# A change to a kernel

A Trainium2 kernel in Tile for eight cores. Each change is traced through the code before it is run; then its result is given, and at the end why.

## The inputs

From the reference program:

~~~python
D_MODEL = 2048
BATCH = 1
SEQ = 256
DEPTH = 2
HEAD_DIM = 64
N_Q_HEADS = 16
N_KV_HEADS = 4
GQA_GROUP = N_Q_HEADS // N_KV_HEADS
ATTN_WIDTH = N_Q_HEADS * HEAD_DIM
KV_WIDTH = N_KV_HEADS * HEAD_DIM
WINDOW = 128
BLOCK = 128
SSM_WIDTH = D_MODEL // 2
SSM_GROUP_CH = 16
SSM_GROUPS = SSM_WIDTH // SSM_GROUP_CH
SSM_STATE = 64
DT_MIN = 1e-3
DT_MAX = 1e-1
D_FF = -(-8 * D_MODEL // (3 * 256)) * 256
OFF_Q = 0
OFF_K = OFF_Q + ATTN_WIDTH
OFF_V = OFF_K + KV_WIDTH
OFF_U = OFF_V + KV_WIDTH
OFF_G = OFF_U + SSM_WIDTH
IN_WIDTH = OFF_G + 2 * D_MODEL
RMS_EPS = 1e-6
kernel_name = "hybrid_swa_sink_s5_gated_block"
~~~

The reference program's inputs, by name, type and shape, before any split over the cores:

~~~text
x: bfloat16 [1, 256, 2048]
norm_mix_g: bfloat16 [2, 2048]
w_in: bfloat16 [2, 2048, 6656]
gate_bias: bfloat16 [2, 4096]
q_norm_g: bfloat16 [2, 64]
k_norm_g: bfloat16 [2, 64]
attn_sinks: bfloat16 [2, 16]
ssm_lambda_re: bfloat16 [2, 64, 64]
ssm_lambda_im: bfloat16 [2, 64, 64]
ssm_log_dt: bfloat16 [2, 64]
ssm_b_re: bfloat16 [2, 64, 64, 16]
ssm_b_im: bfloat16 [2, 64, 64, 16]
ssm_c_re: bfloat16 [2, 64, 16, 64]
ssm_c_im: bfloat16 [2, 64, 16, 64]
ssm_d: bfloat16 [2, 1024]
ssm_glu_w: bfloat16 [2, 1024, 1024]
ssm_glu_b: bfloat16 [2, 1024]
w_attn_branch: bfloat16 [2, 1024, 2048]
w_ssm_branch: bfloat16 [2, 1024, 2048]
w_out: bfloat16 [2, 2048, 2048]
norm_ffn_g: bfloat16 [2, 2048]
w_ffn_in: bfloat16 [2, 2048, 11264]
w_ffn_out: bfloat16 [2, 5632, 2048]
~~~

## The kernel

This version passes the check below. Parts that the changes do not touch are left out, as marked.

~~~python
import contextlib
import math
import numpy as np
import ml_dtypes
import concourse.bass as bass
from concourse import mybir
F32 = mybir.dt.float32
BF = mybir.dt.bfloat16
HF = mybir.dt.float16
I32 = mybir.dt.int32
ALU = mybir.AluOpType
AF = mybir.ActivationFunctionType
AX = mybir.AxisListType
ALL8 = ("core_a", "core_b", "hbm")
GROUPS = [list(range(8))]
EPS = 1e-6
INV2PI = 1.0 / (2.0 * math.pi)
TWO_PI = 6.2831850
PI_ = 3.1415925
MAGIC = 12582912.0
NEG = -1e30
FF = 704
RS = 2 * 0.703952253
RK = RS * RS
RC = 0.703952253 * 2.38924456 / RS
DFF = 5632
def input_shard_spec():
    return {
        "x": (None, None, ALL8),
        "norm_mix_g": (None, ALL8),
# ... lines 31 to 43 left out
        "w_ssm_branch": (None, None, ALL8),
        "w_out": (None, None, ALL8),
        "w_ffn_out": (None, ALL8, None),
    }
def _consts():
    p = np.arange(128)
    t = np.arange(256)
    tv = np.broadcast_to(np.arange(128, dtype=np.float32), (128, 128))
    tm = np.broadcast_to((np.arange(128) > 0).astype(np.float32), (128, 128))
    rowmask = (p[:, None] // 32 == np.arange(4)[None]).astype(np.float32)
    parity = ((p[:, None] // 16) % 2 == np.arange(2)[None]).astype(np.float32)
    dist = (p[:, None] - (t[None] - 128)).astype(np.float32)
    valid = (dist >= 0) & (dist < 128)
    mask = np.where(valid, 0.0, NEG).astype(np.float32)
    ident = np.eye(128, dtype=np.float32)
    cm = (p[None, :] // 32 == np.arange(4)[:, None]).astype(np.float32).reshape(1, 512)
    c1 = np.concatenate([ident, tv, tm, rowmask, parity], axis=1)
    c2 = np.concatenate([np.broadcast_to(cm, (128, 512))], axis=1)
    c3 = np.concatenate([dist, mask], axis=1)
    h = np.arange(1, 17, dtype=np.float32)
    slopes = -np.exp2(-8.0 * h / 16).astype(np.float32).reshape(8, 2)
    return c1.astype(ml_dtypes.bfloat16), c2.astype(ml_dtypes.bfloat16), c3.astype(ml_dtypes.bfloat16), slopes
def kernel(tc, ins, outs):
    nc = tc.nc
    V, S, G, PE, SY = nc.vector, nc.scalar, nc.gpsimd, nc.tensor, nc.sync
    out = outs[0]
    c1, c2, c3, csl = _consts()
    d_1 = nc.inline_tensor(c1, name="c_one")
    d_2 = nc.inline_tensor(c2, name="c_two")
    d_3 = nc.inline_tensor(c3, name="c_three")
    d_sl = nc.inline_tensor(csl, name="c_slopes")
    N1, N2 = c1.shape[1], c2.shape[1]
    es = contextlib.ExitStack()
    with es:
        cpool = es.enter_context(tc.tile_pool(name="const", bufs=1))
        wpool = es.enter_context(tc.tile_pool(name="wts", bufs=1))
        apool = es.enter_context(tc.tile_pool(name="acts", bufs=1))
        ps_mm = es.enter_context(tc.psum_pool(name="psmm", bufs=5))
        ps_sm = es.enter_context(tc.psum_pool(name="pssm", bufs=3))
        pid = SY.partition_id()
        def ct(shape, dt, name):
            return cpool.tile(shape, dt, name=name)
        def at(shape, dt, tag, bufs):
            return apool.tile(shape, dt, name=tag, tag=tag, bufs=bufs)
        def mmps():
            return ps_mm.tile([128, 512], F32, name="mm", tag="mm")
        def smps(shape, dt):
            return ps_sm.tile(shape, dt, name="sm", tag="sm")
        xb_in = at([128, 2, 256], BF, "tg0", 1)
        SY.dma_start(out=xb_in[:], in_=ins["x"][0].rearrange("(h p) c -> p h c", p=128))
        warm = ct([128, 1], F32, "warm")
        V.memset(warm[:], 0.0)
        gn = ct([128, 2, 2, 2], BF, "gn")
        SY.dma_start(out=gn[:, 0], in_=ins["norm_mix_g"][:, :].rearrange("l (f p) -> p l f", p=128))
        SY.dma_start(out=gn[:, 1], in_=ins["norm_ffn_g"][:, :].rearrange("l (f p) -> p l f", p=128))
        cbt = ct([128, N1], BF, "cbt")
        SY.dma_start(out=cbt[:], in_=d_1[:, :])
        ident = cbt[:, 0:128]
        ident16 = ct([128, 128], HF, "ident16")
        V.tensor_copy(ident16[:], ident)
        ident32 = ct([128, 128], F32, "ident32")
        V.tensor_copy(ident32[:], ident)
        tv, tm = cbt[:, 128:256], cbt[:, 256:384]
        rowmask, parity = cbt[:, 384:388], cbt[:, 388:390]
        W = [dict(), dict()]
        wq = []
        DEPTH_Q = 3
        def wdma(dst, src):
            i = SY.dma_start(out=dst, in_=src)
            if len(wq) >= DEPTH_Q:
                tc.add_manual_dep(i.ins, wq[-DEPTH_Q].ins.name,
                                  mybir.DependencyInfo(mybir.DependencyClass.Sync, mybir.DependencyReason.DATA),
                                  reason="weight queue depth")
            wq.append(i)
        def kload(dst, src, step):
            for k in range(0, dst.shape[1], step):
                wdma(dst[:, k:k + step], src[:, k:k + step])
        def win(l):
            return ins["w_in"][l].rearrange("(k p) c -> p k c", p=128)
        def load_uv(l):
            wA = W[l]["A"] = wpool.tile([128, 16, 192], BF, name="wA")
            for ks in (slice(0, 8), slice(8, 16)):
                kload(wA[:, ks, 0:128], win(l)[:, ks, bass.ds(pid * 128 + 1536, 128)], 4)
                kload(wA[:, ks, 128:192], win(l)[:, ks, bass.ds((pid // 2) * 64 + 1280, 64)], 8)
        def load_qk(l):
            wQ = W[l]["Q"] = wpool.tile([128, 16, 192], BF, name="wQ")
            for ks in (slice(0, 8), slice(8, 16)):
                kload(wQ[:, ks, 0:128], win(l)[:, ks, bass.ds(pid * 128, 128)], 4)
                kload(wQ[:, ks, 128:192], win(l)[:, ks, bass.ds((pid // 2) * 64 + 1024, 64)], 8)
        def load_glu(l):
            gl = W[l]["glu"] = wpool.tile([128, 8, 128], BF, name="wglu")
            kload(gl[:], ins["ssm_glu_w"][l].rearrange("(k p) c -> p k c", p=128), 4)
        def load_gates(l):
            wG = W[l]["G"] = wpool.tile([128, 16, 512], BF, name="wG")
            for ks in (slice(0, 4), slice(4, 8), slice(8, 12), slice(12, 16)):
                for a in range(2):
                    kload(wG[:, ks, a * 256:a * 256 + 256], win(l)[:, ks, bass.ds(pid * 256 + 2560 + 2048 * a, 256)], 4)
        def load_branch(l):
            for nm, src in (("ab", "w_attn_branch"), ("sb", "w_ssm_branch")):
                t = W[l][nm] = wpool.tile([128, 8, 256], BF, name="w" + nm)
                kload(t[:], ins[src][l].rearrange("(k p) c -> p k c", p=128), 4)
            t = W[l]["out"] = wpool.tile([128, 16, 256], BF, name="wout")
            kload(t[:], ins["w_out"][l].rearrange("(k p) c -> p k c", p=128), 4)
        def load_ffn(l):
            wf = ins["w_ffn_in"][l].rearrange("(k p) c -> p k c", p=128)
            ch = W[l]["f"] = [[], [], []]
            for gi, (c0, cw, step) in enumerate(((0, 256, 4), (256, 384, 4))):
                for q in range(2):
                    t = wpool.tile([128, 8, 2, cw], BF, name=f"wf{gi}{q}")
# ... lines 153 to 159 left out
            t = W[l]["f5"] = wpool.tile([128, 16, 128], BF, name="wf5")
# ... lines 161 to 166 left out
            for k0, kn in ((0, 2), (2, 2), (4, 1)):
                t = wpool.tile([128, kn, 2048], BF, name=f"wfo{k0}")
# ... lines 169 to 180 left out
        S.dma_start(out=lam[:, 0], in_=ins["ssm_lambda_re"][:, :, :].rearrange("l (j g) p -> (g p) l j", g=2))
        S.dma_start(out=lam[:, 1], in_=ins["ssm_lambda_im"][:, :, :].rearrange("l (j g) p -> (g p) l j", g=2))
# ... lines 183 to 190 left out
        S.dma_start(out=bb_in[:, 0], in_=ins["ssm_b_re"][:, :, :, :].rearrange("l (j g) p h -> (g p) l j h", g=2))
        S.dma_start(out=bb_in[:, 1], in_=ins["ssm_b_im"][:, :, :, :].rearrange("l (j g) p h -> (g p) l j h", g=2))
        cc_in = ct([128, 2, 2, 64], BF, "cc_in")
        G.dma_start(out=cc_in[:, 0], in_=ins["ssm_c_re"][:, :, :, :].rearrange("l g h p -> (g h) l p"))
        G.dma_start(out=cc_in[:, 1], in_=ins["ssm_c_im"][:, :, :, :].rearrange("l g h p -> (g h) l p"))
# ... lines 196 to 198 left out
        for h in range(2):
# ... lines 200 to 202 left out
            V.tensor_copy(xT[h][:], tp[:])
        def bcast(stream, dst, src, **kw):
            with tc.collective(replica_groups=GROUPS, shared_outs=[dst], sems=1, stream=stream) as cc:
                inc = cc.remote_dma_broadcast_einops(dst, src, remote_sem=cc.sems[0], **kw)
                cc.wait_inc(cc.sems[0], inc if isinstance(inc, int) else 16, acquire=[dst])
        EV = {}
        LOCK = set()
        CAP = {"mm": 5, "sm": 3}
        PEND = []
        def R(eng, dur, need=(), lat=0.13, acq=None, rel=None, lock=None, unlock=None, also=None):
            return dict(eng=eng, dur=dur, need=need, lat=lat, acq=acq or {}, rel=rel or {}, lock=lock, unlock=unlock,
                        also=also or {})
        def SET(ev, lat=0.0):
            PEND.append((ev, lat))
        def drive(tasks):
            free = dict(pe=0.0, v=0.0, a=0.0)
            live = []
            for prio, g in tasks:
                live.append(dict(g=g, prio=prio, t=0.0, y=next(g)))
            while live:
                cands = []
                for a in live:
                    y = a["y"]
                    if any(e not in EV for e in y["need"]) or y["lock"] in LOCK:
                        continue
                    if any(CAP[c] < n for c, n in y["acq"].items()):
                        continue
                    if y["eng"] is None:
                        cands.append((-1.0, a))
                        continue
                    cands.append((max([a["t"] + y["lat"], free[y["eng"]]] + [EV[e] for e in y["need"]]), a))
                assert cands, [(a["prio"], a["y"]) for a in live]
                first = min(c[0] for c in cands)
                start, a = min((c for c in cands if c[0] <= first + 0.25), key=lambda c: (c[1]["prio"], c[0]))
                y = a["y"]
                if y["lock"]:
                    LOCK.add(y["lock"])
                for c, n in y["acq"].items():
                    CAP[c] -= n
                try:
                    a["y"] = next(a["g"])
                except StopIteration:
                    live.remove(a)
                end = a["t"]
                if y["eng"] is not None:
                    end = a["t"] = free[y["eng"]] = start + y["dur"]
                    for e, d in y["also"].items():
                        free[e] = max(free[e], start) + d
                for ev, lat in PEND:
                    EV[ev] = end + lat
                PEND.clear()
                for c, n in y["rel"].items():
                    CAP[c] += n
                if y["unlock"]:
                    LOCK.discard(y["unlock"])
        XG, XL, SS = {}, {}, {}
        def send_all(h, sends):
            dsts = [(at([128, 8, n], dt, f"{tag}{h}", 1), src) for (tag, n, dt), src in sends]
            XG[h], SS[h], XL[h] = dsts[0][0], dsts[1][0], dsts[-1][0]
            with tc.collective(replica_groups=GROUPS, shared_outs=[d[:] for d, _ in dsts], sems=len(dsts),
                               stream=f"x{h}") as cc:
                for sem, (dst, src) in zip(cc.sems, dsts):
                    cc.remote_dma_broadcast_einops(dst[:], src, remote_sem=sem, repeat="R p c -> S p R c")
                    cc.wait_inc(sem, 16, acquire=[dst[:]])
                return cc.last_trigger.ins
        def send_x(h, which, l, key=None):
# ... lines 269 to 274 left out
            S.activation(sq[:], xT[h][:], AF.Square)
            yield R("pe", 0.1, acq=dict(sm=1))
            ps = smps([128, 1], F32)
            for f in range(2):
                PE.matmul(ps[:], sq[:, f], ones32[:], start=(f == 0), stop=(f == 1))
            sp = at([128, 1], F32, f"sp{h}", 1)
            yield R("v", 0.1, rel=dict(sm=1))
            V.tensor_scalar(sp[:], ps[:], 1.0 / (2048.0 * RK), EPS / (8.0 * RK), ALU.mult, ALU.add)
            lo = None
# ... lines 284 to 291 left out
            send_all(h, sends)
            if key is not None:
                base = -0.7 if which == 0 else -0.3
                SET(("X",) + key, base + 3.2)
                SET(("SS",) + key, base + 4.0)
                if which == 0:
                    SET(("XL",) + key, 5.0)
        def rsqrt(x, n, tag):
            y = at([128, n], F32, tag, 2)
# ... lines 301 to 308 left out
            for z, c in ((xm, RC), (xn, 1.5)):
                if n == 1:
                    V.scalar_tensor_tensor(t[:], y[:], z[:], y[:], ALU.mult, ALU.mult)
                else:
                    V.tensor_tensor(t[:], y[:], y[:], ALU.mult)
                    V.tensor_tensor(t[:], t[:], z[:], ALU.mult)
                V.scalar_tensor_tensor(y[:], t[:], c, y[:], ALU.add, ALU.mult)
            return y
        def xk(x, k):
            return x[:, k // 2, (k % 2) * 128:(k % 2) * 128 + 128]
        es.enter_context(tc.manual_schedule(engines={mybir.EngineType.PE, mybir.EngineType.DVE, mybir.EngineType.Activation}))
        P = [dict(), dict()]
        lamf = ct([128, 3, 2, 4], F32, "lamf")
# ... lines 322 to 324 left out
        def pt(name):
            return ct([128, 8], F32, name)
        dtt, mag, f0, sn, sh = pt("dtt"), pt("mag"), pt("f0"), pt("sn"), pt("sh")
        t0, t1, t2, t3, fr, fi = pt("t0"), pt("t1"), pt("t2"), pt("t3"), pt("fr"), pt("fi")
# ... lines 329 to 341 left out
        for h in range(2):
            ps = smps([128, 1], F32)
            for f in range(2):
                PE.matmul(ps[:], sqs[h][:, f], ones32[:], start=(f == 0), stop=(f == 1))
            sps.append(at([128, 1], F32, f"sp{h}", 1))
            V.tensor_scalar(sps[h][:], ps[:], 1.0 / (2048.0 * RK), EPS / (8.0 * RK), ALU.mult, ALU.add)
        V.tensor_scalar(t1[:], t1[:], INV2PI, None, ALU.mult)
        for h in range(2):
            los.append(at([128, 2, 128], HF, f"lo{h}", 1))
        V.tensor_scalar(t2[:], t1[:], MAGIC, MAGIC, ALU.add, ALU.subtract)
        for f in range(2):
            V.scalar_tensor_tensor(los[0][:, f], xT[0][:, f], gk[:, f:f + 1], pays[0][:, f], ALU.mult, ALU.subtract)
        V.tensor_tensor(f0[:], t1[:], t2[:], ALU.subtract)
        for f in range(2):
            V.scalar_tensor_tensor(los[1][:, f], xT[1][:, f], gk[:, f:f + 1], pays[1][:, f], ALU.mult, ALU.subtract)
        for h in range(2):
            last = send_all(h, [(("xg", 256, HF), pays[h][:].rearrange("p f t -> p (f t)")), (("ssg", 1, F32), sps[h][:]),
                                (("big", 256, HF), los[h][:].rearrange("p f t -> p (f t)"))])
        def late():
            return tc.issue_after(last)
        cb2 = ct([128, N2], BF, "cb2")
        SY.dma_start(out=cb2[:], in_=d_2[:, :])
        cmask = cb2[:, 0:512].rearrange("p (j c) -> p j c", j=4)
        cb3 = at([128, 512], BF, "wscan", 1)
        SY.dma_start(out=cb3[:], in_=d_3[:, :])
        dist, maskb = cb3[:, 0:256], cb3[:, 256:512]
        pv = ct([128, 4, 2], BF, "pv")
        SY.dma_start(out=pv[:, 0], in_=ins["ssm_d"][:, :].rearrange("l c -> c l"))
        SY.dma_start(out=pv[:, 1], in_=ins["ssm_glu_b"][:, :].rearrange("l c -> c l"))
        for g in range(2):
            SY.dma_start(out=pv[64 * g:64 * g + 64, 2], in_=ins["q_norm_g"][:, :].rearrange("l d -> d l"))
            SY.dma_start(out=pv[64 * g:64 * g + 64, 3], in_=ins["k_norm_g"][:, :].rearrange("l d -> d l"))
        sk = ct([128, 2, 2], BF, "sk")
        SY.dma_start(out=sk[:], in_=ins["attn_sinks"][:, :].unsqueeze(0).to_broadcast([128, 2, 2]))
        gbias = ct([128, 2, 2, 2], BF, "gbias")
        for l in range(2):
            for a in range(2):
                SY.dma_start(out=gbias[:, l, a],
                             in_=ins["gate_bias"][l, bass.ds(pid * 256 + 2048 * a, 256)].rearrange("(f p) -> p f", p=128))
        gbh = ct([128, 2, 2, 2], F32, "gbh")
        slope = ct([128, 2], F32, "slope")
        SY.dma_start(out=slope[:], in_=d_sl[bass.ds(pid, 1), :].to_broadcast([128, 2]))
        load_qk(0)
        load_glu(0)
# ... lines 386 to 388 left out
        mc, ms_ = pt("mc"), pt("ms128")
        def frac(dst, tmp, src):
            G.tensor_scalar(tmp, src, MAGIC, MAGIC, ALU.add, ALU.subtract)
            G.tensor_tensor(dst, src, tmp, ALU.subtract)
        def rot128():
            G.tensor_scalar(t1[:], f0[:], 128.0, None, ALU.mult)
            frac(t1[:], t2[:], t1[:])
            S.activation(ms_[:], t1[:], AF.Sin, scale=TWO_PI)
            S.activation(mc[:], t1[:], AF.Sin, scale=PI_)
            G.tensor_tensor(mc[:], mc[:], mc[:], ALU.mult)
            G.tensor_scalar(mc[:], mc[:], -2.0, 1.0, ALU.mult, ALU.add)
            G.tensor_tensor(mc[:], mc[:], mag[:], ALU.mult)
            G.tensor_tensor(ms_[:], ms_[:], mag[:], ALU.mult)
        def tables(l):
            E = (V, G)[l]
            F = at([128, 4, 128], F32, ("m1", "s")[l], 1)
            N = at([128, 4, 128], F32, ("m2", "fsrc")[l], 1)
            E.tensor_tensor(F[:], tv.unsqueeze(1).to_broadcast([128, 4, 128]),
                            f0[:, 4 * l:4 * l + 4].unsqueeze(2).to_broadcast([128, 4, 128]), ALU.mult)
            E.tensor_scalar(N[:], F[:], MAGIC, MAGIC, ALU.add, ALU.subtract)
            E.tensor_tensor(F[:], F[:], N[:], ALU.subtract)
            sinT = ct([128, 4, 128], BF, f"sinT{l}")
            cosT = ct([128, 4, 128], BF, f"cosT{l}")
            S.activation(N[:], F[:], AF.Sin, scale=PI_)
            S.activation(sinT[:], F[:], AF.Sin, scale=TWO_PI)
            S.activation(N[:], N[:], AF.Square)
            E.tensor_scalar(cosT[:], N[:], -2.0, 1.0, ALU.mult, ALU.add)
            P[l]["sin"], P[l]["cos"] = sinT, cosT
        def coeffs():
            S.activation(sn[:], f0[:], AF.Sin, scale=TWO_PI)
            S.activation(sh[:], f0[:], AF.Sin, scale=PI_)
            V.tensor_tensor(t0[:], sh[:], sh[:], ALU.mult)
            V.tensor_scalar(t0[:], t0[:], -2.0, 1.0, ALU.mult, ALU.add)
            V.tensor_tensor(t0[:], t0[:], mag[:], ALU.mult)
            V.tensor_scalar(t0[:], t0[:], -1.0, None, ALU.add)
            V.tensor_tensor(sn[:], sn[:], mag[:], ALU.mult)
            V.tensor_tensor(t1[:], lr, lr, ALU.mult)
            V.tensor_tensor(t2[:], li, li, ALU.mult)
            V.tensor_tensor(t1[:], t1[:], t2[:], ALU.add)
            V.reciprocal(t1[:], t1[:])
            V.tensor_tensor(t2[:], t0[:], lr, ALU.mult)
            V.tensor_tensor(t3[:], sn[:], li, ALU.mult)
            V.tensor_tensor(t2[:], t2[:], t3[:], ALU.add)
            V.tensor_tensor(fr[:], t2[:], t1[:], ALU.mult)
            V.tensor_tensor(t2[:], sn[:], lr, ALU.mult)
            V.tensor_tensor(t3[:], t0[:], li, ALU.mult)
            V.tensor_tensor(t2[:], t2[:], t3[:], ALU.subtract)
            V.tensor_tensor(fi[:], t2[:], t1[:], ALU.mult)
        rm32 = ct([128, 4], F32, "rm32")
        G.tensor_copy(rm32[:], rowmask)
        pvf = ct([128, 4, 2], F32, "pvf")
        kg8 = ct([128, 2], F32, "kg8")
        nsk = ct([128, 2, 2], F32, "nsk")
        bias = ct([128, 2, 256], F32, "bias")
        hgb = ct([128, 2], F32, "hgb")
        def misc_prep():
            G.tensor_copy(pvf[:], pv[:])
            G.tensor_scalar(gbh[:], gbias[:], 0.5, None, ALU.mult)
            G.tensor_scalar(kg8[:], pvf[:, 3], 8.0, None, ALU.mult)
            G.tensor_scalar(nsk[:], sk[:], -1.0, None, ALU.mult)
            G.tensor_scalar(hgb[:], pvf[:, 1], 0.5, None, ALU.mult)
        def bias_prep():
            for h in range(2):
                G.tensor_scalar(bias[:, h], dist, slope[:, h:h + 1], None, ALU.mult)
                G.tensor_tensor(bias[:, h], bias[:, h], maskb, ALU.add)
        def layer_prep_b(l):
            p = P[l]
            sl = slice(4 * l, 4 * l + 4)
            bbp = at([128, 2, 4, 32], BF, "bbp", 1)
            d0 = at([128, 4, 128], F32, "d0", 1)
            frb = fr[:, sl].unsqueeze(2).to_broadcast([128, 4, 16])
            fib = fi[:, sl].unsqueeze(2).to_broadcast([128, 4, 16])
            tab = at([128, 2, 4, 16], F32, "pa", 1)
            tcd = at([128, 2, 4, 16], F32, "s", 1)
            with late():
                G.memset(bbp[:], 0.0)
                for E, t, x, y, ri, op in (((V, G)[l], tab, 0, 1, 0, ALU.subtract), (G, tcd, 1, 0, 1, ALU.add)):
                    E.tensor_tensor(t[:, 0], bb_in[:, x, l], frb, ALU.mult)
                    E.tensor_tensor(t[:, 1], bb_in[:, y, l], fib, ALU.mult)
                    for g in range(2):
                        r = slice(64 * g, 64 * g + 64)
                        E.tensor_tensor(bbp[r, ri, :, 16 * g:16 * g + 16], t[r, 0], t[r, 1], op)
                G.tensor_tensor(d0[:], tm.unsqueeze(1).to_broadcast([128, 4, 128]),
                                mag[:, sl].unsqueeze(2).to_broadcast([128, 4, 128]), ALU.mult)
            p["d0"] = d0
            p["BT"] = []
            for ri in range(2):
                tp = smps([128, 128], BF)
                PE.transpose(tp[:], bbp[:, ri].rearrange("p j h -> p (j h)"), ident)
                bt = at([128, 4, 128], BF, f"BT{ri}", 1)
                if l == 0 and ri == 0:
                    V.tensor_tensor(bt[:], tp[:].unsqueeze(1).to_broadcast([128, 4, 128]),
                                    rowmask.unsqueeze(2).to_broadcast([128, 4, 128]), ALU.mult)
                else:
                    for j in range(4):
                        S.activation(bt[:, j], tp[:], AF.Copy, scale=rm32[:, j:j + 1])
                p["BT"].append(bt)
        def layer_prep_c(l):
            p = P[l]
            E = G
            cts = []
            for ri in range(2):
                cp = at([128, 2, 64], BF, "cp", 1)
                for g in range(2):
                    E.tensor_scalar(cp[:, g], cc_in[:, ri, l], parity[:, g:g + 1], None, ALU.mult)
                tp = smps([128, 128], BF)
                PE.transpose(tp[:], cp[:].rearrange("p g q -> p (g q)"), ident)
                for sgn in ((1.0, -1.0) if ri == 0 else (-1.0,)):
                    c = at([128, 4, 128], BF, f"CT{ri}{int(sgn > 0)}", 1)
                    tc_ = at([128, 128], BF, "ctmp", 1)
                    S.activation(tc_[:], tp[:], AF.Copy, scale=sgn)
                    G.tensor_tensor(c[:], tc_[:].unsqueeze(1).to_broadcast([128, 4, 128]), cmask, ALU.mult)
                    cts.append(c)
            p["Cr"], p["nCr"], p["nCi"] = cts
            dd = at([128, 128], BF, "dd", 1)
            E.tensor_scalar(dd[:], ident, pvf[:, 0, l:l + 1], None, ALU.mult)
            p["D"] = dd
        vpad = [[ct([128, 192], HF, f"vpad{b}_{q}") for b in range(2)] for q in range(2)]
        for q in range(2):
            for b in range(2):
                G.memset(vpad[q][b][:, 64:128], 0.0)
        ST = {}
        def t_norm(l, h, which):
            key = (which, l, h)
            yield R("v", 1.1, need=[("SS",) + key])
            ss = at([128, 1], F32, f"ss{h}", 2)
            V.tensor_reduce(ss[:], SS[h][:].rearrange("p r o -> p (r o)"), AX.X, ALU.add)
            r = rsqrt(ss, 1, f"r{which}{h}")
            yield R("pe", 0.3, acq=dict(sm=1))
            ps = smps([128, 128], F32)
            PE.matmul(ps[:], r[:].to_broadcast([128, 128]), ident32[:], start=True, stop=True)
            yield R("a", 0.4, rel=dict(sm=1))
            rr = at([128, 128], F32, f"rr{h}", 1)
            S.activation(rr[:], ps[:], AF.Copy)
            rh = None
            if which == 0:
                rh = at([128, 128], HF, f"rh{h}", 1)
                S.activation(rh[:], ps[:], AF.Copy)
            RR[key] = (r, rr, rh)
            SET(("RR",) + key)
        RR = {}
        KP = {}
        CARRY = {}
        def t_ssm(l, h):
            key = (0, l, h)
            yield R("pe", 1.05, need=[("X",) + key], acq=dict(mm=1))
            st = ST[l, h] = {}
            p = P[l]
            xg = st["xg"] = XG[h]
            st["xl"] = XL[h]
            ps = mmps()
            for k in range(16):
                PE.matmul(ps[:, 0:128], W[l]["A"][:, k, 0:128], xk(xg, k), start=(k == 0), stop=(k == 15))
            SET(("S1", l, h))
            yield R("a", 0.25, rel=dict(mm=1))
            uT = at([128, 128], HF, f"uT{h}", 1)
            S.activation(uT[:], ps[:, 0:128], AF.Copy)
            yield R("pe", 0.55, need=[("PREP", l)], lock="ssm", acq=dict(sm=2))
            bps = []
            for ri in range(2):
                bp = smps([128, 4, 128], F32)
                for j in range(4):
                    PE.matmul(bp[:, j], p["BT"][ri][:, j], uT[:], start=True, stop=True)
                bps.append(bp)
            yield R("a", 1.0, rel=dict(sm=2))
            bu = at([128, 2, 4, 128], BF, "bu", 1)
            for ri in range(2):
                S.activation(bu[:, ri], bps[ri][:], AF.Copy)
            yield R("v", 0.8, need=[("RR",) + key])
            rh = RR[key][2]
            rb = rh[:].unsqueeze(1).to_broadcast([128, 4, 128])
            cr = at([128, 4, 128], BF, "cr", 1)
            sr = at([128, 4, 128], BF, "sr", 1)
            us = at([128, 128], HF, f"us{h}", 1)
            V.tensor_tensor(cr[:], p["cos"][:], rb, ALU.mult)
            V.tensor_tensor(sr[:], p["sin"][:], rb, ALU.mult)
            V.tensor_tensor(us[:], uT[:], rh[:], ALU.mult)
            m1 = at([128, 2, 4, 128], BF, "m1", 1)
            m2 = at([128, 2, 4, 128], BF, "m2", 1)
            for ri in range(2):
                yield R("v", 0.67)
                V.tensor_tensor(m1[:, ri], bu[:, ri], cr[:], ALU.mult)
                V.tensor_tensor(m2[:, ri], bu[:, ri], sr[:], ALU.mult)
            yield R("v", 0.75, need=[("C2", l)] if h else [])
            bp_ = at([128, 2, 4, 128], BF, "bu", 1)
            V.tensor_tensor(bp_[:, 0], m1[:, 0], m2[:, 1], ALU.add)
# ... lines 575 to 577 left out
            w = at([128, 2, 4, 128], BF, "wscan", 1)
            for ri in range(2):
                yield R("v", 1.15)
                V.tensor_tensor_scan(w[:, ri].rearrange("p j t -> p (j t)"), p["d0"][:].rearrange("p j t -> p (j t)"),
                                     bp_[:, ri].rearrange("p j t -> p (j t)"), 0.0, ALU.mult, ALU.add)
            pc = at([128, 2, 4, 128], BF, "m1", 1)
            pz = at([128, 2, 4, 128], BF, "m2", 1)
            for ri in range(2):
                yield R("v", 0.67)
                V.tensor_tensor(pc[:, ri], w[:, ri], p["cos"][:], ALU.mult)
                V.tensor_tensor(pz[:, ri], w[:, ri], p["sin"][:], ALU.mult)
                if ri == 1:
                    break
                yield R("pe", 0.6, acq=dict(sm=1))
                y = smps([128, 128], F32)
                PE.matmul(y[:], p["D"][:], us[:], start=True, stop=False)
                for src, cm in ((pc[:, 0], p["Cr"]), (pz[:, 0], p["nCi"])):
                    for j in range(4):
                        PE.matmul(y[:], cm[:, j], src[:, j], start=False, stop=False)
            yield R("pe", 0.55, unlock="ssm")
            for src, cm in ((pc[:, 1], p["nCi"]), (pz[:, 1], p["nCr"])):
                for j in range(4):
                    PE.matmul(y[:], cm[:, j], src[:, j], start=False, stop=(cm is p["nCr"] and j == 3))
            SET(("C", l, h))
            if h == 0:
                yield R("v", 0.32)
                c2 = CARRY[l] = at([128, 2, 4], F32, "c2", 1)
                ca = at([128, 2, 4], F32, "ca", 1)
                sl = slice(4 * l, 4 * l + 4)
                V.tensor_tensor(c2[:], w[:, :, :, 127], mc[:, sl].unsqueeze(1).to_broadcast([128, 2, 4]), ALU.mult)
                V.tensor_tensor(ca[:], w[:, :, :, 127], ms_[:, sl].unsqueeze(1).to_broadcast([128, 2, 4]), ALU.mult)
                V.tensor_tensor(c2[:, 0], c2[:, 0], ca[:, 1], ALU.subtract)
                V.tensor_tensor(c2[:, 1], c2[:, 1], ca[:, 0], ALU.add)
                SET(("C2", l))
            q = at([128, 128], F32, f"gq{h}", 1)
            yield R("a", 0.16)
            S.activation(q[:], y[:], AF.Square)
            yield R("v", 0.36)
            V.tensor_scalar(q[:], q[:], 0.044715, 1.0, ALU.mult, ALU.add)
            V.tensor_tensor(q[:], q[:], y[:], ALU.mult)
            yield R("a", 0.2)
            S.activation(q[:], q[:], AF.Tanh, scale=math.sqrt(2.0 / math.pi))
            yield R("v", 0.2, rel=dict(sm=1))
            g2 = at([128, 128], HF, f"g2{h}", 1)
            V.scalar_tensor_tensor(g2[:], q[:], 1.0, y[:], ALU.add, ALU.mult)
            gg = at([128, 8, 128], HF, f"gg{h}", 1)
            bcast(f"g{h}", gg[:], g2[:], repeat="R p c -> S p R c")
            SET(("G", l, h), 2.6)
            yield R("pe", 0.55, need=[("G", l, h)], acq=dict(sm=1))
            z = smps([128, 128], F32)
            for k in range(8):
                PE.matmul(z[:], W[l]["glu"][:, k], gg[:, k], start=(k == 0), stop=(k == 7))
            SET(("GLU", l, h))
            yield R("a", 0.25, rel=dict(sm=1))
            th = at([128, 128], F32, f"gq{h}", 1)
            S.activation(th[:], z[:], AF.Tanh, bias=hgb[:, l:l + 1], scale=0.25)
            yield R("v", 0.2)
            y2 = at([128, 128], HF, f"y2{h}", 1)
# ... lines 636 to 638 left out
            st["ysg"] = yg
            SET(("Y", l, h), 2.6)
        def t_attn(l, h):
            key = (0, l, h)
            yield R("pe", 1.6, need=[("S1", l, h), ("WQ", l)], acq=dict(mm=1))
            st = ST[l, h]
            w = W[l]["Q"]
            ps = mmps()
            for k in range(16):
                PE.matmul(ps[:, 0:192], xk(st["xg"], k), w[:, k], start=(k == 0), stop=False)
            yield R("pe", 1.6, need=[("XL",) + key])
            for k in range(16):
                PE.matmul(ps[:, 0:192], xk(st["xl"], k), w[:, k], start=False, stop=(k == 15))
            yield R("pe", 0.8)
            for k in range(16):
                PE.matmul(ps[:, 192:256], xk(st["xg"], k), W[l]["A"][:, k, 128:192], start=(k == 0), stop=(k == 15))
            SET(("QK", l, h))
            yield R("a", 0.3, need=[("RR",) + key])
            r = RR[key][0]
            qk = at([128, 3, 64], F32, f"qk{h}", 1)
            S.activation(qk[:].rearrange("p a d -> p (a d)"), ps[:, 0:192], AF.Copy, scale=r[:])
            yield R("a", 0.25, rel=dict(mm=1))
            vp = vpad[l][h]
            S.activation(vp[:].rearrange("p (a d) -> p a d", d=64)[:, 0::2, :],
                         ps[:, 192:256].unsqueeze(1).to_broadcast([128, 2, 64]), AF.Copy, scale=r[:])
            yield R("v", 0.75, need=["MISC"] + ([("AT", l, 0)] if h else []), lock="attn")
            nb = h + 1
            sq = at([128, 3, 64], F32, "qn", 1)
# ... lines 667 to 674 left out
            for i in range(3):
                V.tensor_scalar(qn[:, i], qk[:, i].unsqueeze(1).to_broadcast([128, 2, 64]), ss[:, i:i + 1], None, ALU.mult)
            yield R("pe", 0.4, acq=dict(sm=1))
            tp = smps([128, 3, 128], F32)
            for i in range(3):
                PE.transpose(tp[:, i], qn[:, i].rearrange("p a d -> p (a d)"), ident32[:])
            yield R("a", 0.36)
            qT = at([128, 2, 128], HF, "qT", 1)
            S.activation(qT[:], tp[:, 0:2], AF.Copy, scale=pvf[:, 2, l:l + 1])
            yield R("a", 0.25)
            if h == 0:
# ... lines 686 to 802 left out
        def t_ffn(l, h):
# ... lines 804 to 808 left out
            for gi in range(3):
# ... lines 810 to 822 left out
                if gi == 0 and l == 1:
                    yield R("pe", 0.43, acq=dict(sm=1))
                    tp = smps([128, 2, 128], F32)
                    for f in range(2):
                        PE.transpose(tp[:, f], xT[h][:, f], ident32[:])
                    yield R("a", 0.35, rel=dict(sm=1))
                    xtok = at([128, 256], F32, f"tg{h}", 1)
                    S.activation(xtok[:], tp[:].rearrange("p f t -> p (f t)"), AF.Copy)
                if gi == 2:
                    SET(("S6", l, h))
                nj = 2 if gi < 2 else 1
                rr = None
                yield R("v", 0.2 * nj, need=[("RR",) + key])
                rr = RR[key][1]
                rb = rr[:].unsqueeze(1).to_broadcast([128, nj, 128])
                g1 = at([128, 2, 128], HF, f"g1{h}", 1)
                V.tensor_tensor(g1[:, 0:nj], psv[:, 0:nj, 0], rb, ALU.mult)
# ... lines 840 to 843 left out
                u1 = at([128, 2, 128], HF, f"u1{h}", 1)
                S.activation(th[:, 0:nj], g1[:, 0:nj], AF.Tanh, scale=0.5)
                if gi == 2:
                    S.activation(th[0:64, 1], g1[0:64, 1], AF.Tanh, scale=0.5)
                    S.activation(u1[0:64, 1], psv[64:128, 1, 0], AF.Copy)
                V.tensor_tensor(u1[:, 0:nj], psv[:, 0:nj, 1], rb, ALU.mult)
                if gi == 2:
                    V.tensor_tensor(u1[0:64, 1], u1[0:64, 1], rr[0:64], ALU.mult)
                yield R("v", 0.5, rel=dict(mm=1))
                aT = at([128, 2, 128], HF, f"aT{gi}{h}", 1)
                V.scalar_tensor_tensor(th[:, 0:nj], th[:, 0:nj], 1.0, g1[:, 0:nj], ALU.add, ALU.mult)
                V.tensor_tensor(aT[:, 0:nj], th[:, 0:nj], u1[:, 0:nj], ALU.mult)
                act += [aT[:, j] for j in range(nj)]
                if gi == 2:
                    V.scalar_tensor_tensor(th[0:64, 1], th[0:64, 1], 1.0, g1[0:64, 1], ALU.add, ALU.mult)
                    V.tensor_tensor(act5[h][0:64], th[0:64, 1], u1[0:64, 1], ALU.mult)
                    act.append(act5[h][:])
                else:
                    yield R("pe", 1.05, acq=dict(mm=1))
            fo = W[l]["fo"]
            src = None
            for n in range(4):
                yield R("pe", 1.6, acq=dict(mm=1), lock="s7" if n == 0 else None)
                ps = mmps()
                if n == 0:
                    src = at([128, 8, 256], HF, "fsrc", 1)
                if l == 0:
                    for b in range(4):
                        for k in range(6):
                            c = 512 * n + 128 * b
                            PE.matmul(ps[:, 128 * b:128 * b + 128], fo[k][:, c:c + 128], act[k],
                                      start=(k == 0), stop=(k == 5))
                else:
                    for k in range(6):
                        PE.matmul(ps[:], act[k], fo[k][:, 512 * n:512 * n + 512], start=(k == 0), stop=(k == 5))
                if n == 3:
                    SET(("S7", l, h))
                dst = src[:, 2 * n:2 * n + 2].rearrange("p s c -> p (s c)")
                if n % 2 == 0:
                    yield R("a", 0.48, rel=dict(mm=1))
                    S.activation(dst, ps[:], AF.Copy, scale=0.5)
                else:
                    yield R("v", 0.6, rel=dict(mm=1))
                    V.tensor_scalar(dst, ps[:], 0.5, None, ALU.mult)
            rc = at([128, 8, 256], HF, f"big{h}", 1)
            bcast(f"f{h}", rc[:], src[:], rearrange="R p S c -> S p R c")
            SET(("AA", l, h), 3.3)
            yield R("pe", 1.05, need=[("AA", l, h)], acq=dict(mm=1), unlock="s7")
            ps = mmps()
            for q in range(8):
                PE.matmul(ps[:, 0:256], ident16[:], rc[:, q], start=(q == 0), stop=(q == 7))
            yield R("v", 0.35, rel=dict(mm=1))
            if l == 0:
                V.tensor_tensor(xT[h][:].rearrange("p f t -> p (f t)"), xT[h][:].rearrange("p f t -> p (f t)"),
                                ps[:, 0:256], ALU.add)
                yield from send_x(h, 0, 1, (0, 1, h))
            else:
                xo = at([128, 256], BF, f"lo{h}", 1)
                V.tensor_tensor(xo[:], xtok[:], ps[:, 0:256], ALU.add)
                xf = at([128, 8, 256], BF, f"big{h}", 1)
                bcast(f"o{h}", xf[:], xo[:], repeat="R p c -> S p R c")
                SY.dma_start(out=out[0, 128 * h:128 * h + 128, :], in_=xf[:].rearrange("p r c -> p (r c)"))
        def t_load():
            for need, f in ((("QK", 0, 1), load_uv), (("QK", 0, 1), load_qk), (("GLU", 0, 1), load_glu),
                            (("GM", 0, 1), load_gates), (("S5", 0, 1), load_branch), (("S7", 0, 1), load_ffn)):
                yield R(None, 0.0, need=[need])
                f(1)
        def t_prep():
            yield R(None, 0.0)
            tables(0)
            coeffs()
            yield R("pe", 0.2, lat=13.0, acq=dict(sm=2))
            layer_prep_b(0)
            SET(("PREP", 0), 1.2)
            yield R("pe", 0.2, need=[("S1", 0, 0)], rel=dict(sm=2))
            with late():
                misc_prep()
                layer_prep_c(0)
                rot128()
                bias_prep()
                tables(1)
            SET("MISC", 3.0)
            yield R("pe", 0.2, need=[("C", 0, 1), ("S4", 0, 0)], lat=3.0, acq=dict(sm=1))
            layer_prep_b(1)
            yield R("pe", 0.2, lat=2.0, rel=dict(sm=1))
            layer_prep_c(1)
            SET(("PREP", 1), 3.0)
        EV.update({("X", 0, 0, 0): 9.0, ("X", 0, 0, 1): 11.5, ("SS", 0, 0, 0): 11.0, ("SS", 0, 0, 1): 13.0,
                   ("XL", 0, 0, 0): 17.0, ("XL", 0, 0, 1): 18.5,
                   ("WQ", 0): 19.0, ("WQ", 1): 0.0, ("WG", 0): 26.0, ("WG", 1): 0.0})
        tasks = [(0, t_load()), (5, t_prep())]
        for l in range(2):
            for h in range(2):
                b = 100 * l + 10 * h
                tasks += [(b + 1, t_ssm(l, h)), (b + 2, t_attn(l, h)), (b + 0, t_merge(l, h)), (b + 0, t_norm(l, h, 0)),
                          (b + 0, t_norm(l, h, 1)), (b + 300, t_gate(l, h)), (b + 120, t_ffn(l, h))]
        drive(tasks)
~~~

## The check

Each version is built for the chip and then run in the instruction-level simulator with its race detector on. The run must end, and the outputs must be finite and agree with the reference within bounds. A version can fail by a data race, a semaphore race, a deadlock, NaN or inf, wrong values, a read of memory that it has not written, or a refusal by the build. The simulator fills memory that was never written with NaN and refuses most reads of bytes that still belong to an earlier tile. Tile gives a tile its slot at its first write; tiles of one tag take their slots in the order in which the code first writes them, while other ready work may be reordered; a deadlock over slots is found when the kernel is built.

## Change 1, to the kernel above

~~~diff
--- before.py
+++ after.py
@@ -56,23 +56,20 @@
     valid = (dist >= 0) & (dist < 128)
     mask = np.where(valid, 0.0, NEG).astype(np.float32)
     ident = np.eye(128, dtype=np.float32)
-    cm = (p[None, :] // 32 == np.arange(4)[:, None]).astype(np.float32).reshape(1, 512)
     c1 = np.concatenate([ident, tv, tm, rowmask, parity], axis=1)
-    c2 = np.concatenate([np.broadcast_to(cm, (128, 512))], axis=1)
     c3 = np.concatenate([dist, mask], axis=1)
     h = np.arange(1, 17, dtype=np.float32)
     slopes = -np.exp2(-8.0 * h / 16).astype(np.float32).reshape(8, 2)
-    return c1.astype(ml_dtypes.bfloat16), c2.astype(ml_dtypes.bfloat16), c3.astype(ml_dtypes.bfloat16), slopes
+    return c1.astype(ml_dtypes.bfloat16), c3.astype(ml_dtypes.bfloat16), slopes
 def kernel(tc, ins, outs):
     nc = tc.nc
     V, S, G, PE, SY = nc.vector, nc.scalar, nc.gpsimd, nc.tensor, nc.sync
     out = outs[0]
-    c1, c2, c3, csl = _consts()
+    c1, c3, csl = _consts()
     d_1 = nc.inline_tensor(c1, name="c_one")
-    d_2 = nc.inline_tensor(c2, name="c_two")
     d_3 = nc.inline_tensor(c3, name="c_three")
     d_sl = nc.inline_tensor(csl, name="c_slopes")
-    N1, N2 = c1.shape[1], c2.shape[1]
+    N1 = c1.shape[1]
     es = contextlib.ExitStack()
     with es:
         cpool = es.enter_context(tc.tile_pool(name="const", bufs=1))
@@ -359,9 +356,6 @@
                                 (("big", 256, HF), los[h][:].rearrange("p f t -> p (f t)"))])
         def late():
             return tc.issue_after(last)
-        cb2 = ct([128, N2], BF, "cb2")
-        SY.dma_start(out=cb2[:], in_=d_2[:, :])
-        cmask = cb2[:, 0:512].rearrange("p (j c) -> p j c", j=4)
         cb3 = at([128, 512], BF, "wscan", 1)
         SY.dma_start(out=cb3[:], in_=d_3[:, :])
         dist, maskb = cb3[:, 0:256], cb3[:, 256:512]
@@ -434,8 +428,6 @@
             V.tensor_tensor(t3[:], t0[:], li, ALU.mult)
             V.tensor_tensor(t2[:], t2[:], t3[:], ALU.subtract)
             V.tensor_tensor(fi[:], t2[:], t1[:], ALU.mult)
-        rm32 = ct([128, 4], F32, "rm32")
-        G.tensor_copy(rm32[:], rowmask)
         pvf = ct([128, 4, 2], F32, "pvf")
         kg8 = ct([128, 2], F32, "kg8")
         nsk = ct([128, 2, 2], F32, "nsk")
@@ -475,34 +467,30 @@
             for ri in range(2):
                 tp = smps([128, 128], BF)
                 PE.transpose(tp[:], bbp[:, ri].rearrange("p j h -> p (j h)"), ident)
-                bt = at([128, 4, 128], BF, f"BT{ri}", 1)
-                if l == 0 and ri == 0:
-                    V.tensor_tensor(bt[:], tp[:].unsqueeze(1).to_broadcast([128, 4, 128]),
-                                    rowmask.unsqueeze(2).to_broadcast([128, 4, 128]), ALU.mult)
+                bt = at([128, 128], BF, f"BT{ri}", 1)
+                if ri == 0:
+                    V.tensor_copy(bt[:], tp[:])
                 else:
-                    for j in range(4):
-                        S.activation(bt[:, j], tp[:], AF.Copy, scale=rm32[:, j:j + 1])
+                    S.activation(bt[:], tp[:], AF.Copy)
                 p["BT"].append(bt)
         def layer_prep_c(l):
             p = P[l]
-            E = G
+            E = (V, G)[l]
             cts = []
             for ri in range(2):
-                cp = at([128, 2, 64], BF, "cp", 1)
+                cp = at([128, 2, 64], BF, f"cp{ri}", 1)
                 for g in range(2):
                     E.tensor_scalar(cp[:, g], cc_in[:, ri, l], parity[:, g:g + 1], None, ALU.mult)
                 tp = smps([128, 128], BF)
                 PE.transpose(tp[:], cp[:].rearrange("p g q -> p (g q)"), ident)
                 for sgn in ((1.0, -1.0) if ri == 0 else (-1.0,)):
-                    c = at([128, 4, 128], BF, f"CT{ri}{int(sgn > 0)}", 1)
-                    tc_ = at([128, 128], BF, "ctmp", 1)
-                    S.activation(tc_[:], tp[:], AF.Copy, scale=sgn)
-                    G.tensor_tensor(c[:], tc_[:].unsqueeze(1).to_broadcast([128, 4, 128]), cmask, ALU.mult)
+                    c = at([128, 128], BF, f"CT{ri}{int(sgn > 0)}", 1)
+                    S.activation(c[:], tp[:], AF.Copy, scale=sgn)
                     cts.append(c)
             p["Cr"], p["nCr"], p["nCi"] = cts
-            dd = at([128, 128], BF, "dd", 1)
-            E.tensor_scalar(dd[:], ident, pvf[:, 0, l:l + 1], None, ALU.mult)
-            p["D"] = dd
+        def d_prep(l):
+            dd = P[l]["D"] = at([128, 128], BF, "dd", 1)
+            G.tensor_scalar(dd[:], ident, pvf[:, 0, l:l + 1], None, ALU.mult)
         vpad = [[ct([128, 192], HF, f"vpad{b}_{q}") for b in range(2)] for q in range(2)]
         for q in range(2):
             for b in range(2):
@@ -548,7 +536,7 @@
             for ri in range(2):
                 bp = smps([128, 4, 128], F32)
                 for j in range(4):
-                    PE.matmul(bp[:, j], p["BT"][ri][:, j], uT[:], start=True, stop=True)
+                    PE.matmul(bp[:, j], p["BT"][ri][32 * j:32 * j + 32], uT[32 * j:32 * j + 32], start=True, stop=True)
                 bps.append(bp)
             yield R("a", 1.0, rel=dict(sm=2))
             bu = at([128, 2, 4, 128], BF, "bu", 1)
@@ -593,11 +581,11 @@
                 PE.matmul(y[:], p["D"][:], us[:], start=True, stop=False)
                 for src, cm in ((pc[:, 0], p["Cr"]), (pz[:, 0], p["nCi"])):
                     for j in range(4):
-                        PE.matmul(y[:], cm[:, j], src[:, j], start=False, stop=False)
+                        PE.matmul(y[32 * j:32 * j + 32], cm[:, 32 * j:32 * j + 32], src[:, j], start=False, stop=False)
             yield R("pe", 0.55, unlock="ssm")
             for src, cm in ((pc[:, 1], p["nCi"]), (pz[:, 1], p["nCr"])):
                 for j in range(4):
-                    PE.matmul(y[:], cm[:, j], src[:, j], start=False, stop=(cm is p["nCr"] and j == 3))
+                    PE.matmul(y[32 * j:32 * j + 32], cm[:, 32 * j:32 * j + 32], src[:, j], start=False, stop=(cm is p["nCr"]))
             SET(("C", l, h))
             if h == 0:
                 yield R("v", 0.32)
@@ -912,19 +900,21 @@
             yield R(None, 0.0)
             tables(0)
             coeffs()
-            yield R("pe", 0.2, lat=13.0, acq=dict(sm=2))
+            yield R("pe", 0.2, lat=14.0, acq=dict(sm=2))
             layer_prep_b(0)
-            SET(("PREP", 0), 1.2)
-            yield R("pe", 0.2, need=[("S1", 0, 0)], rel=dict(sm=2))
+            SET(("PREP", 0), 0.5)
+            yield R("pe", 0.2, need=[("S1", 0, 0), ("RR", 0, 0, 0)], lat=1.0, rel=dict(sm=2))
+            layer_prep_c(0)
             with late():
                 misc_prep()
-                layer_prep_c(0)
+                d_prep(0)
                 rot128()
                 bias_prep()
                 tables(1)
-            SET("MISC", 3.0)
+            SET("MISC", 6.0)
             yield R("pe", 0.2, need=[("C", 0, 1), ("S4", 0, 0)], lat=3.0, acq=dict(sm=1))
             layer_prep_b(1)
+            d_prep(1)
             yield R("pe", 0.2, lat=2.0, rel=dict(sm=1))
             layer_prep_c(1)
             SET(("PREP", 1), 3.0)
~~~

### Trace

1. Hunks, in order.
- `_consts` and the head of `kernel`: drop `cm`, `c2`, `d_2`, `N2`.
- After `late`: drop `cb2`, its SP load and `cmask`.
- `rm32` and its GpSimd copy go.
- `layer_prep_b`: `bt` shrinks from `[128, 4, 128]` to `[128, 128]`, tags `BT0`, `BT1`; written by VectorE for ri 0 and ScalarE for ri 1.
- `layer_prep_c`: engine `(V, G)[l]`, tags `cp0`/`cp1` instead of one `cp`, `c` is `[128, 128]`, `ctmp` goes.
- `d_prep` is new, tag `dd`, on GpSimd.
- `t_ssm`, input: the matmul takes partitions `32j:32j+32` of `BT` and `uT`, output `bp[:, j]`, tag `sm`.
- `t_ssm`, output: matmuls write `y[32j:32j+32]` from 32 columns of `cm`; `stop` changes.
- `t_prep`: latencies, an added `need` on `("RR", 0, 0, 0)`, calls reordered, `MISC` later.

2. Removed names. In the printed code `cmask` is read only by the removed `G.tensor_tensor(c[:], ...)`, and `rm32` only by the removed activation loop. `rowmask` remains a slice of `cbt`. Left-out lines cannot be checked for these names. The removed `cb2` DMA takes with it the wait of the removed readers.

3. Is the new input algebra the old one? Before, `bt[:, j]` was `tp` with rows outside `p // 32 == j` zeroed, so contraction over 128 rows gave only rows 32j to 32j+31. Now j=0 contracts rows 0–31, j=1 rows 32–63, j=3 rows 96–127. Row order of `tp` is `(j h)` with 32 h per j, so the rows correspond. Both operands start at the same partition, one of 0/32/64/96. Values agree.

4. Is the output algebra the old one? `cmask` kept columns with `c // 32 == j`, so output rows 32j to 32j+31 received only `src[:, j]`. The new form writes those rows from those columns: j=0 writes 0–31, j=2 writes 64–95, j=3 writes 96–127. Same sum.

5. Accumulation bits of `y`. `PE.matmul(y[:], p["D"][:], us[:], start=True, stop=False)` clears the four quadrants and sets the bits of 128 columns in all of them. Each following matmul has `start=False` and one whole quadrant, so it adds there. In each quadrant the four additions are Cr, nCi, nCi, nCr, and `stop=(cm is p["nCr"])` marks the last one; the Trainium skill's PSUM page says `last_mm` has no observable effect.

6. Do these four column tiles collide in `y`'s bank? They contract all 128 rows, so they differ only in column tile and in quadrant. The PSUM page lets different column tiles access one bank at once, on disjoint partitions. No conflict arises here.

7. Now the input matmuls. `bp = smps([128, 4, 128], F32)` holds 4 × 128 × 4 = 2048 bytes per partition, exactly one bank. For ri=0:
- j=0: stationary `BT[0:32]`, moving `uT[0:32]`, row tile 0, output columns 0–127, partitions 0–127.
- j=1: `BT[32:64]`, `uT[32:64]`, row tile 32, output columns 128–255, same partitions, same bank.
- j=2: row tile 64, columns 256–383, same bank.
- j=3: row tile 96, columns 384–511, same bank.
For ri=1 the same four repeat in another slot's bank.
Can j=0 and j=1 be in flight together? K is 32, so each occupies a different row group. The TensorE page states that matmuls on different row groups run concurrently, with starts about 4 ns apart, while one matmul of 128 columns streams for at least 53 ns. They overlap.

8. Is that overlap allowed? The PSUM page says that different row tiles cannot access the same PSUM bank at the same time, that software must synchronise them, and that such writes into one bank × quadrant raise the collision error from 4 fp32 columns up; here there are 128 columns in each of four quadrants. Disjoint columns do not help, since the conflict is by bank and quadrant.
What orders them? The `for j` loop has no wait, no other engine's instruction and no data dependency between j and j+1: destinations are disjoint and the operands were ready before. Tile gives two TensorE instructions queue order only, which does not cover different row tiles sharing a bank. `tc.manual_schedule` fixes issue order on PE; it adds no completion wait. In the old form all four contracted 128 rows, one row tile, so the matter did not exist. This suspicion stands: an unordered PSUM bank conflict on the first `t_ssm(0, 0)`, repeated for both ri, both halves and both layers.

9. Bits of `bp`. Each j has `start=True` and clears the bank's bits, data untouched, with no later accumulation. Were the writes ordered, the values would be right.

10. Python-time order of the new names. `t_prep`'s second step first starts at lat 14.0 and holds two of three `sm`. `t_ssm`'s input step acquires `sm=2`, and `CAP["sm"]` is 1, so it stays out until `t_prep` reaches its next step, which runs `layer_prep_c(0)` and `d_prep(0)` before `CAP[c] += n`. Thus `p["Cr"]` and `p["D"]` exist before `t_ssm` names them.

11. Does the added `need` on RR lock the driver? `t_norm(0, 0, 0)` needs `("SS", 0, 0, 0)` at 11.0 and one `sm`; one remains. It sets RR near 13 and releases. `("S1", 0, 0)` needs only `mm`. The step becomes ready, so no assertion.

12. Engine rules for the rest. `V.tensor_copy(bt[:], tp[:])` reads bf16 PSUM, which VectorE may do, and writes SBUF. `S.activation(c[:], tp[:], AF.Copy, scale=sgn)` likewise. `V.tensor_scalar` with bf16 `parity` as pointer scalar is legal, as VectorE reads a scalar at its own dtype. GpSimd in `d_prep` touches `ident`, `pvf`, `dd`, all SBUF.

13. Who writes `pvf` before `d_prep(0)`? `misc_prep()` precedes it in the same `late()` block, with `G.tensor_copy(pvf[:], pv[:])`. The dependency to the D matmul runs through `dd`.

14. Tag reuse in layer 1. `BT`, `CT` and `dd` have one slot each. Layer 1's writes follow `need=[("C", 0, 1), ...]`, set after the final output matmuls of half 1 have been issued, so no reader of the old tiles comes later on PE. `cp0`/`cp1` merely separate what was one slot. Space falls overall.

15. Weighing. Algebra, names, slots and driver order close. What remains is step 8: four row tiles of one PE writing one 2 KiB bank with nothing between them, met at the first `t_ssm` step after PREP. It is structural, not schedule-dependent, and the expected first failure is a race report on the PSUM bank. The remaining doubt is whether the check models row-tile concurrency; if it does not, the numbers would come out right.

Verdict before the run: it fails with a data race (chance of passing: 24 in 100).

### Result

The version failed with a data race.

~~~text
concourse.bass_interp.WorkerRaceCondition: Worker process crashed during simulation: 1 (exit code 1), 2 (exit code 1), 3 (exit code 1), 5 (exit code 1), 6 (exit code 1), 8 (exit code 1)
Worker 1 raised bass_rust.PsumBankConflict: PSUM bank conflict (core 0): PE WRITE(sm_515) and the earlier PE WRITE(sm_515) both use PSUM bank 7, partitions 0-31, and nothing orders them: the earlier instruction is PE instruction #88 and engine PE is only synchronized with PE instructions through #82. PSUM collision: two Tensor Engine matmuls from different row tiles (stationary operands at SBUF partitions 0 and 32, tiling mode 32x128) write the same PSUM bank quadrant (partitions 0-127 and 0-127) without ordering. The PE array runs different row tiles of one tiling mode concurrently; on trn2 t [cut]
Prior Instruction I-516 :  PE Matmult wait:S[Activation_88]>=17 out=[dt.float32@sm_515_set:[[512, 128], [1, 128]]] in=[dt.float16@uT0_385_set:[[128, 32], [1, 128]], dt.bfloat16@BT0_456_set:[[128, 32], [1, 128]]] start_tensor_calc=True stop_tensor_calc=True tile_size=(32, 128) tile_position=(0, 0) ldweights=False  layer=timed_kernel
Current Instruction I-517 :  PE Matmult out=[dt.float32@sm_515_set+128:[[512, 128], [1, 128]]] in=[dt.float16@uT0_385_set+4096:[[128, 32], [1, 128]], dt.bfloat16@BT0_456_set+4096:[[128, 32], [1, 128]]] start_tensor_calc=True stop_tensor_calc=True tile_size=(32, 128) tile_position=(32, 0) ldweights=False  layer=timed_kernel
Prior Instruction Traceback:
File "kernel.py", line 930, in kernel
drive(tasks)
File "kernel.py", line 240, in drive
a["y"] = next(a["g"])
File "kernel.py", line 539, in t_ssm
PE.matmul(bp[:, j], p["BT"][ri][32 * j:32 * j + 32], uT[32 * j:32 * j + 32], start=True, stop=True)
~~~

## Trying a fix

Step 8 found this. I-516 and I-517 are j=0 and j=1 of `sm_515`, row tiles 0 and 32 in bank 7; the message is cut after "trn2 t". A repair must give each live bank one row tile and order its reuse through ScalarE's read.

~~~diff
--- before.py
+++ after.py
@@ -533,14 +533,11 @@
             S.activation(uT[:], ps[:, 0:128], AF.Copy)
             yield R("pe", 0.55, need=[("PREP", l)], lock="ssm", acq=dict(sm=2))
-            bps = []
-            for ri in range(2):
-                bp = smps([128, 4, 128], F32)
-                for j in range(4):
-                    PE.matmul(bp[:, j], p["BT"][ri][32 * j:32 * j + 32], uT[32 * j:32 * j + 32], start=True, stop=True)
-                bps.append(bp)
+            bu = at([128, 2, 4, 128], BF, "bu", 1)
+            for j in range(4):
+                bp = smps([128, 2, 128], F32)
+                for ri in range(2):
+                    PE.matmul(bp[:, ri], p["BT"][ri][32 * j:32 * j + 32], uT[32 * j:32 * j + 32], start=True, stop=True)
+                S.activation(bu[:, :, j], bp[:], AF.Copy)
             yield R("a", 1.0, rel=dict(sm=2))
-            bu = at([128, 2, 4, 128], BF, "bu", 1)
-            for ri in range(2):
-                S.activation(bu[:, ri], bps[ri][:], AF.Copy)
             yield R("v", 0.8, need=[("RR",) + key])
             rh = RR[key][2]
~~~

Each `bp` now holds both `ri` results of one `j`, so its bank sees one row tile. A later `j` takes another slot or waits for the copy that frees one. The step still holds two of three `sm` slots, and every copy is emitted before the next matmul pair, so no slot deadlock should arise. Space is unchanged. The doubts are the column tiles of `y` and the new preparation order, which the first fault may have hidden. Chance of passing: 82 in 100.

The patched version passed the check.

The run confirms that, with one row tile per live `bp` bank, the race is gone and the numbers hold; it was not run on a chip. One row tile per live bank is one repair and not the only one, as the "must" before the patch has it: completion waits between the matmuls of different row tiles in one bank would order them too. The patch cures the fault and keeps the compact `BT` and the 32-row products. It gives up the split between the PE and ScalarE steps: four copies instead of two, emitted in the PE step, and a later `j` may wait on PE for a copy. The `R("a", 1.0, rel=dict(sm=2))` step now emits nothing.

## Why change 1 failed

The deciding rule, from the Trainium skill's PSUM page, is that different row tiles of one tiling mode may not write one bank quadrant without ordering, disjoint columns included. Before the change these lines were protected by full contraction over a masked `bt`, which kept all four products in one row tile. A chip would be harmed: the page reports error 1004 for such pairs at 4 or more fp32 columns. Not run on one.

The trace in hindsight. The forecast before the first run was right. Steps 7 and 8 decided it, and they hold. Step 15's doubt whether the check models row-tile concurrency is settled: it does. The column-tiled writes to `y` cleared in step 6 are untouched by the patch, and the patched version passed in the simulator. Step 2 left open whether unprinted lines read the removed names; the run passed, so none that ran did.

To carry over. When a masked full-height matmul is cut into 32-row slices of its operands, check whether the slices' outputs share a PSUM bank quadrant: different row tiles of one tiling mode that write one bank quadrant need ordering, or else separate banks or quadrants, even on disjoint columns.
